# A change to a kernel

A Trainium2 kernel in raw Bass. Each change is traced through the code before it is run; then its result is given, and at the end why.

## The inputs

From the reference program:

~~~python
D_MODEL = 1024
BATCH = 1
SEQ = 512
DEPTH = 1
CHUNK = 64
ATTN_HEADS = 8
ATTN_KV_HEADS = 2
ATTN_GROUP = ATTN_HEADS // ATTN_KV_HEADS
HEAD_DIM = D_MODEL // 16
WINDOW = 128
WINDOW_CHUNKS = WINDOW // CHUNK
ROPE_THETA = 500000.0
ROT_DIM = HEAD_DIM // 4
ATTN_SCALE = 1.0 / math.sqrt(HEAD_DIM)
HGRN_HEADS = 4
HGRN_DK = 128
HGRN_DV = (D_MODEL // 2) // HGRN_HEADS
HGRN_CHUNK = CHUNK
ATTN_Q_W = ATTN_HEADS * HEAD_DIM
ATTN_KV_W = ATTN_KV_HEADS * HEAD_DIM
HGRN_K_W = HGRN_HEADS * HGRN_DK
HGRN_V_W = HGRN_HEADS * HGRN_DV
SPLITS = (ATTN_Q_W, ATTN_KV_W, ATTN_KV_W, HGRN_K_W, HGRN_K_W, HGRN_V_W, HGRN_V_W, D_MODEL, D_MODEL)
IN_WIDTH = sum(SPLITS)
PEER_HEADS = 8
PEER_NKEYS = 128
PEER_EXPERTS = PEER_NKEYS * PEER_NKEYS
PEER_QDIM = 256
PEER_HALF = PEER_QDIM // 2
PEER_TOPK = 16
PEER_BLOCK = 128
ALPHA = (2 * DEPTH) ** 0.25
BETA = (8 * DEPTH) ** -0.25
LN_EPS = 1e-5
RMS_EPS = 1e-6
NEG_INF = -1e30
kernel_name = "hybrid_swa_hgrn2_peer_deepnorm"
~~~

The reference program's inputs, by name, type and shape:

~~~text
x: float32 [1, 512, 1024]
positions: int32 [1, 512]
w_in: float32 [1, 1024, 4864]
attn_sinks: float32 [1, 8]
hgrn_lb: float32 [2, 512]
hgrn_norm_g: float32 [1, 128]
w_proj_attn: float32 [1, 512, 1024]
w_proj_hgrn: float32 [1, 512, 1024]
w_out: float32 [1, 1024, 1024]
ln1_g: float32 [1, 1024]
ln1_b: float32 [1, 1024]
peer_wq: float32 [1, 1024, 2048]
peer_keys: float32 [1, 2, 128, 128]
peer_u: float32 [1, 16384, 1024]
peer_v: float32 [1, 16384, 1024]
ln2_g: float32 [1, 1024]
ln2_b: float32 [1, 1024]
~~~

## The kernel

This version passes the check below. Parts that the changes do not touch are left out, as marked.

~~~python
import math
from contextlib import ExitStack
import concourse.bass as bass
from concourse import mybir
P = 128
F32 = mybir.dt.float32
U32 = mybir.dt.uint32
I32 = mybir.dt.int32
ALU = mybir.AluOpType
ACT = mybir.ActivationFunctionType
AX_X = mybir.AxisListType.X
S, D = 512, 1024
T = S // P
KC = D // P
CH = 64
NC = S // CH
HEADS, KVH, HD = 8, 2, 64
PAIRS = HEADS // 2
ROT = HD // 4
HALF = ROT // 2
HH, DK, DV = 4, 128, 128
TOKW = HEADS * HD + 2 * KVH * HD + 2 * HH * DV
# ... lines 23 to 26 left out
PH, NK, TOPK = 8, 128, 16
NE = PH * TOPK
HIGH = TOPK // 2
CAND = HIGH * TOPK + HIGH
SCALE = 1.0 / math.sqrt(HD)
NEG = -1e30
LOWEST = -3.0e38
ALPHA = 2.0 ** 0.25
LN_EPS = 1e-5
RMS_EPS = 1e-6
RING, ITEMW = 3, 2048
TW = 256
N_HQF, N_TOK, N_MIX, N_OUT, N_WQ = 4, TOKW // TW, 3 * KC // 2, D // TW, PH
TOK_EARLY = 5
I_TOK = N_HQF
I_MIX = I_TOK + N_TOK
I_OUT = I_MIX + N_MIX
I_WQ = I_OUT + N_OUT
ITEMS = I_WQ + N_WQ
KEPT = N_HQF
RINGED = ITEMS - KEPT
SLOTS = 12
GATHERED = (0, 1)
DENSE = (2, 3)
ND = len(DENSE) * P
EXPERTS = NK
RINGED_ACT = 32
BATCH = 8
SPILL = 64
FIRST = SPILL + RINGED_ACT
UBUFS, VBUFS = 4, 6
LAST = 4
GROUP = 32
GROUPS = ND // GROUP
QUAD = 4
QUADS = ND // QUAD
GBLK = 8
EXP1_AT = 24
EXP_AT = 49
TURN_AT = 51
SPREAD_AT, SPREAD_END = 52, 82
ROOT0_Q = 44
GELU1_AT = FIRST + 12
PAIR = 2
EARLY_ROWS, PAIR_ROWS, HALF_ROWS = 204, 7, 8
HOT_ROWS = 30
MID_ROWS = 314
ACT_BACK_LEAD = 12
AT_CUM, AT_SOFT, AT_HGRN, AT_SOFT2, AT_CAUSAL, AT_STATE, AT_REC, AT_MIX, PAIR_STEP = 44, 50, 52, 56, 64, 68, 76, 90, 16
ODD_STEP, AT_OUT, OUT_STEP, HGRN_STEP, STATE_STEP = 5, 152, 9, 3, 2
ROUTE_ROWS = 6
FG_HEAD, ROPE_HEAD = 4, 6
ROUTE_STEPS = 17
GELU_M = 5
ROPE, SOFT_ARG, V_ZERO, KQ = 1, 2, 3, 4
def rows_at(i):
    return min(4 * NE, MID_ROWS + int(3.2 * min(i, EXPERTS - FIRST)) + int(1.15 * max(0, i - EXPERTS + FIRST)))
NORM1_W = min(i for i in range(EXPERTS) if rows_at(i) == 4 * NE)
def quads_by(c):
    return min(QUADS, max(0, (c - SPREAD_AT + 1) * QUADS // (SPREAD_END - SPREAD_AT)))
def at_mix(m):
    return AT_MIX + PAIR_STEP * (m // 2) + ODD_STEP * (m % 2)
assert at_mix(GELU_M) <= NE < at_mix(GELU_M + 1)
PI2_A = 6.28125
PI2_B = math.floor((2 * math.pi - PI2_A) * 2 ** 19) / 2 ** 19
PI2_C = 2 * math.pi - PI2_A - PI2_B
MAGIC = 1.5 * 2 ** 23
class Front:
    def __init__(self, name, t0, nt, item0, sem):
        self.name, self.t0, self.nt, self.item0 = name, t0, nt, item0
        self.n, self.nc = nt * P, 2 * nt
        self.xT_in = sem(f"{name}_xT_in")
        self.x_in = sem(f"{name}_x_in")
        self.proj_done = sem(f"{name}_proj_done")
        self.proj_out = sem(f"{name}_proj_out")
        self.reached = sem(f"{name}_reached")
        self.qk_turned = sem(f"{name}_qk_turned")
        self.qk_out = sem(f"{name}_qk_out")
        self.score_done = sem(f"{name}_score_done")
        self.score_out = sem(f"{name}_score_out")
        self.soft_exp = sem(f"{name}_soft_exp")
# ... lines 108 to 145 left out
def build(nc, x, xT, w_items, keysT, pos, inv_freq, sinks, lb_logits, norm_g,
          ln1, ln2, ident_d, causal_d, chunk_d, iota_d, u_rows, v_rows, u_cols, v_cols, gates_d, act_d, out):
    with ExitStack() as ctx:
        def sb(name, shape, dt=F32):
            return ctx.enter_context(nc.sbuf_tensor(name, shape, dt))
        def sem(name):
            return ctx.enter_context(nc.semaphore(name))
        KB = 256
        arena = sb("arena", [P, 198 * KB])
        def view(kb, *dims, parts=P, dt=F32):
            n = 1
            for d in dims:
                n *= d
            a = arena[0:parts, int(kb * KB):int(kb * KB) + n]
            if dt != F32:
                a = a.bitcast(dt)
            if len(dims) == 1:
                return a
            names = "abcd"[:len(dims)]
            return a.rearrange(f"p ({' '.join(names)}) -> p {' '.join(names)}",
                               **{k: d for k, d in zip(names[1:], dims[1:])})
        rows = view(0, SLOTS, D)
        u_buf = view(48, UBUFS, KC, P)
        ring = view(64, RING, ITEMW)
        v_buf = [view(kb, D) for kb in (140, 144, 64, 68, 72, 76)]
        x1 = view(88, T, D)
        ln_gb = view(182, 2, D)
        acc = [view(190, D), x1[:, 0, :]]
# ... lines 174 to 180 left out
        act_ring = [act_batch[k // BATCH][:, k % BATCH, :] for k in range(RINGED_ACT)]
        stage = [view(148, EXPERTS, GROUP), view(64, EXPERTS, GROUP)]
        g_buf = [view(148 + 8 * k, GROUPS, GBLK, GROUP) for k in range(2)]
        hot = view(164, 2, 2 * QUAD, NK)
# ... lines 185 to 188 left out
        sci = view(179.5, PH, TOPK, dt=U32)
        half_i = view(177, 2, NE, dt=U32)
        half_f = view(180, 2, NE)
        half_t = view(177, NE)
        e12 = view(181, 2, NE)
        cand = view(172, PH // 2, CAND)
        onehot = view(164, 2, NE // 2, TOPK)
        kept = [view(kb, ITEMW) for kb in (116, 124, 132, 167)]
        cand0, onehot0 = view(164, 1, CAND), view(165, 2, TOPK, TOPK)
# ... lines 198 to 224 left out
        bank = ctx.enter_context(nc.psum_tensor("bank", [P, 8, 512], F32))
# ... lines 226 to 228 left out
        A = Front("a", 0, 1, 0, sem)
        B = Front("b", 1, T - 1, RINGED, sem)
# ... lines 231 to 242 left out
        row_used = sem("row_used")
        hid_ready = sem("hid_ready")
        gelu_done = sem("gelu_done")
        gate_arg = sem("gate_arg")
        gate_exp = sem("gate_exp")
        pick_ready = sem("pick_ready")
        pick_turned = sem("pick_turned")
        pick_out = sem("pick_out")
        hot_ready = sem("hot_ready")
        g_done = sem("g_done")
        g_out = sem("g_out")
        g_stored = [sem(f"g_stored{i}") for i in range(2)]
        g_in = [sem(f"g_in{i}") for i in range(2)]
        u_in = [sem(f"u_in{i}") for i in range(UBUFS)]
        v_in = [sem(f"v_in{i}") for i in range(VBUFS)]
        h_done = sem("h_done")
        act_done = sem("act_done")
        spilled = [sem(f"spilled{k}") for k in range(2)]
        act_back = [sem(f"act_back{k}") for k in range(2)]
        w_ready = sem("w_ready")
        o_done = sem("o_done")
        var2_ready = sem("var2_ready")
        std2_ready = sem("std2_ready")
        y2_ready = sem("y2_ready")
        out_done = [sem(f"out_done{k}") for k in range(2)]
        A.tok = view(0, 1, TOKW)
        A.HQ, A.HF, A.KH = (view(7 + 2 * k, HH, A.n) for k in range(3))
        A.SQ, A.BC = view(13, 2, A.n), view(14, 2, A.n)
        A.rot = view(15, 4, 1, HEADS + KVH, HALF)
        A.qT = view(17, A.nc, HEADS, CH, parts=HD)
        A.SC = view(21, A.nc, PAIRS, P)
        A.PT = view(25, A.nc, PAIRS, P)
        A.attnT, A.recT = view(29, PAIRS, A.n), view(31, HH, A.n)
        A.kendT, A.AT, A.otok = view(33, 1, HH, DK), view(35, 1, HH, P), view(37, 1, HH, DV)
        A.ST = [view(39, HH, DV), view(41, HH, DV), state_in[:, :, :]]
        A.mixT = view(43, KC, A.n)
        A.sig = view(47, 2, 2, A.n)
        A.osq = view(49, HH, DV)
        A.act_in = view(190, KC, A.n)
        A.qTp = view(140, 2 * PH, A.n)
        A.s12 = view(156, 1, 2 * PH * NK)
        B.HQ, B.HF = view(92, HH, B.n), view(98, HH, B.n)
        B.act_in = view(104, KC, B.n)
        B.tok = view(116, B.nt, TOKW)
        B.qTp = view(116, 2 * PH, B.n)
        B.rot = view(140, 4, B.nt, HEADS + KVH, HALF)
        B.qT = view(140, B.nc, HEADS, CH, parts=HD)
        B.PT = view(140, B.nc, PAIRS, P)
        B.SC = view(152, B.nc, PAIRS, P)
# ... lines 292 to 302 left out
        for F in (A, B):
            F.mx, F.snk, F.den = (mxb[:, k, 2 * F.t0:2 * F.t0 + F.nc, :] for k in range(3))
            F.decay = decayb[:, :, 2 * F.t0:2 * F.t0 + F.nc]
            F.rms = rmsb[:, F.t0:F.t0 + F.nt, :]
            F.x1 = x1[:, F.t0:F.t0 + F.nt, :]
            F.kT = F.tok[0:HD, :, K0 - KVH * P:K0].rearrange("p t (g k) -> p t g k", g=KVH)
            F.v_even, F.v_odd = F.tok[:, :, 0:KVH * HD], F.tok[:, :, KVH * HD:2 * KVH * HD]
        CONSTS = 11
        def chunk(i):
            return (SPILL + i) % EXPERTS
        def act_slot(i):
            return act_ring[(SPILL + i) % RINGED_ACT]
        def batch_spilled(eng, b):
            eng.wait_ge(spilled[b % 2], 16 * (b // 2 + 1))
        def out_units(F):
            return ([(k, t) for k in range(N_OUT - 2) for t in range(F.nt)]
                    + [(k, t) for t in range(F.nt) for k in range(N_OUT - 2, N_OUT)])
        def item(F, k):
            return kept[k] if k < KEPT else ring[:, (F.item0 + k - KEPT) % RING, :]
        def item_in(eng, F, k):
            if k < KEPT:
                eng.wait_ge(kept_in[k], 16)
            else:
                n = F.item0 + k - KEPT
                eng.wait_ge(w_in[n % RING], 16 * (n // RING + 1))
        def item_used(eng, F, k):
# ... lines 329 to 332 left out
            elif k < I_OUT:
                pair, part = (k - I_MIX) // 3, (k - I_MIX) % 3
                if part < 2:
                    eng.wait_ge(F.gate_done, 2 * pair + part + 1)
                else:
                    eng.wait_ge(F.mix_done, 2 * pair + 2)
            elif k < I_WQ:
                eng.wait_ge(F.y_done, out_units(F).index((k - I_OUT, F.nt - 1)) + 1)
            else:
                eng.wait_ge(F.pq_done, 2 * (k - I_WQ + 1))
        class Chain:
            def __init__(self, eng):
                self.eng, self.n = eng, 0
            def __call__(self, ins):
                ins.then_inc(step, 1)
                self.n += 1
                return ins
            def wait(self):
                self.eng.wait_ge(step, self.n)
            def gate(self):
                self.wait()
                self.eng.sem_inc(route_gate, 1)
        block = ctx.enter_context(nc.Block())
        @block.sync
        def _(sp):
            def load(F, k):
                if k < KEPT:
                    sp.dma_start(item(F, k), w_items[k]).then_inc(kept_in[k], 16)
                    return
                n = F.item0 + k - KEPT
                if n >= RING:
                    old = n - RING
                    item_used(sp, *((A, old + KEPT) if old < RINGED else (B, old - RINGED + KEPT)))
                sp.dma_start(item(F, k), w_items[k]).then_inc(w_in[n % RING], 16)
            def load_xT(F):
                sp.dma_start(F.act_in, xT.rearrange("(c p) t -> p c t", p=P)[:, :, F.t0 * P:(F.t0 + F.nt) * P]
                             ).then_inc(F.xT_in, 16)
            def load_x(F):
                sp.dma_start(F.x1, x.rearrange("(t p) d -> p t d", p=P)[:, F.t0:F.t0 + F.nt, :]).then_inc(F.x_in, 16)
            load_xT(A)
            load(A, 0)
# ... lines 374 to 397 left out
            def load_u(c):
                if c >= UBUFS:
                    sp.wait_ge(h_done, c - UBUFS + 1)
                sp.dma_start(u_buf[:, c % UBUFS, :, :], u_cols[c].rearrange("p (k e) -> p k e", k=KC)
                             ).then_inc(u_in[c % UBUFS], 16)
            def load_v(i):
                if i >= VBUFS:
                    sp.wait_ge(o_done, i - VBUFS + 1)
                sp.dma_start(v_buf[i % VBUFS], v_cols[chunk(i)]).then_inc(v_in[i % VBUFS], 16)
            def load_gates(b):
                if b >= 2:
                    sp.wait_ge(w_ready, GBLK * (b - 1))
                src = gates_d.rearrange("g p (b n) -> b p g n", b=EXPERTS // GBLK)
                sp.dma_start(g_buf[b % 2].rearrange("p g c t -> p g (c t)"), src[chunk(b * GBLK) // GBLK]
                             ).then_inc(g_in[b % 2], 16)
            def spill(b):
                sp.wait_ge(act_done, BATCH * (b + 1))
                if b >= 2:
                    batch_spilled(sp, b - 2)
                sp.dma_start(act_d[b], act_batch[b % len(act_batch)].rearrange("p c t -> p (c t)")
                             ).then_inc(spilled[b % 2], 16)
            def load_act(b):
                first = EXPERTS - SPILL + BATCH * b
                sp.wait_ge(o_done, first + BATCH - RINGED_ACT)
                if b >= 2:
                    sp.wait_ge(w_ready, first - BATCH)
                sp.dma_start(act_batch[(SPILL + first) // BATCH % len(act_batch)].rearrange("p c t -> p (c t)"), act_d[b]
                             ).then_inc(act_back[b % 2], 16)
            sp.wait_ge(B.pq_done, 2 * PH)
            for c in range(FIRST + UBUFS):
                load_u(c)
                b, late = divmod(c - BATCH - UBUFS, BATCH)
                if late == 0 and 0 <= b < SPILL // BATCH:
                    spill(b)
            sp.wait_ge(idx_ready, 2 * PH)
            for i in range(2):
                load_v(i)
            for k in range(2):
                sp.wait_ge(g_stored[k], 16 * (GROUPS // 2))
            load_gates(0)
            for i in range(2, VBUFS):
                load_v(i)
            load_gates(1)
            for k in range(2):
                batch_spilled(sp, SPILL // BATCH - 2 + k)
            for i in range(EXPERTS):
                if i + VBUFS < EXPERTS:
                    load_v(i + VBUFS)
                if FIRST + UBUFS + i < EXPERTS:
                    load_u(FIRST + UBUFS + i)
                if i % GBLK == GBLK // 2 and i // GBLK + 2 < EXPERTS // GBLK:
                    load_gates(i // GBLK + 2)
                b, late = divmod(i - (EXPERTS - SPILL - ACT_BACK_LEAD), BATCH)
                if late == 0 and 0 <= b < SPILL // BATCH:
                    load_act(b)
            for n, t in enumerate(DENSE):
                sp.wait_ge(y2_ready, len(GATHERED) + n + 1)
                sp.dma_start(out[t * P:(t + 1) * P, :], x1[:, t, :]).then_inc(out_done[1], 16)
            for k in range(2):
                sp.wait_ge(out_done[k], 32)
        @block.tensor
        def _(pe):
            mm = nc.tensor.matmul
            turn = nc.tensor.transpose
            def front(F, other=None):
                n, nt = F.n, F.nt
                pe.wait_ge(F.xT_in, 16)
                if other is not None:
                    pe.wait_ge(other.pq_out, 2 * PH)
                for b in range(2 * N_HQF):
                    item_in(pe, F, b // 2)
                    w = item(F, b // 2).rearrange("p (c n) -> p c n", c=KC)
                    if b >= 4:
                        pe.wait_ge(F.proj_out, b - 3)
                    for c in range(KC):
                        last = mm(bank[:, b % 4, 0:n], w[:, c, b % 2 * P:(b % 2 + 1) * P], F.act_in[:, c, :],
                                  start=c == 0, stop=c == KC - 1)
                    last.then_inc(F.proj_done, 1)
                def project_tok(k):
                    item_in(pe, F, I_TOK + k)
                    w = item(F, I_TOK + k).rearrange("p (c n) -> p c n", c=KC)
                    for t in range(nt):
                        b = 2 * N_HQF + k * nt + t
                        pe.wait_ge(F.proj_out, b - 3)
                        for c in range(KC):
                            last = mm(bank[:, b % 4, 0:TW], F.act_in[:, c, t * P:(t + 1) * P], w[:, c, :],
                                      start=c == 0, stop=c == KC - 1)
                        last.then_inc(F.proj_done, 1)
# ... lines 486 to 491 left out
                for t in range(nt):
                    for part in range(3):
                        u = 3 * t + part
                        if u >= 4:
                            pe.wait_ge(F.qk_out, u - 3)
                        for k in range(4 if part < 2 else 2):
                            h = 4 * part + k
                            last = turn(bank[0:HD, 4 + u % 4, k * P:(k + 1) * P],
# ... lines 500 to 502 left out
                for c in range(F.nc):
                    if c >= 4:
                        pe.wait_ge(F.score_out, c - 3)
                    for j in range(PAIRS):
# ... lines 507 to 509 left out
                        if c % 2:
                            last = mm(o, q, F.kT[:, c // 2, g, :], start=True, stop=True)
                        else:
                            last = mm(o[:, 0:CH], q, F.kT[:, c // 2, g, 0:CH], start=True, stop=True)
                            if c or F.t0:
                                before = F.kT[:, c // 2 - 1, g, CH:P] if c else k_last[:, g, :]
                                last = mm(o[:, CH:P], q, before, start=True, stop=True)
                    last.then_inc(F.score_done, 1)
                for k in range(TOK_EARLY, N_TOK):
                    project_tok(k)
                def turn_weights(c):
                    pe.wait_ge(F.soft_done, c + 1)
                    if c >= 2:
                        pe.wait_ge(F.w_outT, c - 1)
                    for j in range(PAIRS):
                        last = turn(bank[:, 4 + c % 2, j * P:(j + 1) * P], F.SC[:, c, j, :], ident[:, :])
                    last.then_inc(F.w_turned, 1)
                def times_v(c):
# ... lines 528 to 530 left out
                    for j in range(PAIRS):
# ... lines 532 to 534 left out
                        for hh in range(2):
                            o = bank[hh * HD:(hh + 1) * HD, 6 + c % 2, j * CH:(j + 1) * CH]
                            p = F.PT[:, c, j, hh * CH:(hh + 1) * CH]
                            if c % 2:
                                last = mm(o, F.tok[:, c // 2, vc], p, start=True, stop=True)
                            else:
                                first = c == 0 and F.t0 == 0
                                last = mm(o, F.v_even[:, c // 2, vz], p, start=True, stop=first)
                                if not first:
                                    before = F.v_odd[:, c // 2 - 1, vz] if c else v_last[:, vz]
                                    last = mm(o, before, p, start=False, stop=True)
                    last.then_inc(F.av_done, 1)
# ... lines 547 to 568 left out
                def chunk_kv(c):
                    if c >= states:
                        return
                    t, cc = c // 2, c % 2
                    pe.wait_ge(F.kend_out, t + 1)
                    if c >= 2:
                        pe.wait_ge(F.state_ready, c)
                    for h in range(HH):
                        last = mm(bank[:, c % 2, h * DV:(h + 1) * DV], F.kendT[cc * CH:(cc + 1) * CH, t, h, :],
                                  F.tok[cc * CH:(cc + 1) * CH, t, I0 + h * DV:I0 + (h + 1) * DV], start=True, stop=True)
                    last.then_inc(F.kv_done, 1)
# ... lines 580 to 593 left out
                def turn_rec(t):
                    pe.wait_ge(F.rec_ready, t + 1)
                    if t >= 2:
                        pe.wait_ge(F.rec_out, t - 1)
                    for h in range(HH):
                        last = turn(bank[:, 6 + t % 2, h * P:(h + 1) * P], F.otok[:, t, h, :], ident[:, :])
                    last.then_inc(F.rec_turned, 1)
# ... lines 601 to 606 left out
                def gates(m):
                    k = I_MIX + 3 * (m // 2) + m % 2
                    item_in(pe, F, k)
                    w = item(F, k).rearrange("p (c n) -> p c n", n=P)
                    if m >= 2:
                        pe.wait_ge(F.mix_out, m - 1)
                    b = 4 * (m % 2)
                    for g in range(2):
                        for c in range(KC):
                            last = mm(bank[:, b + g, 0:n], w[:, g * KC + c, :], F.act_in[:, c, :],
                                      start=c == 0, stop=c == KC - 1)
                    last.then_inc(F.gate_done, 1)
                def branches(m):
                    k = I_MIX + 3 * (m // 2) + 2
                    item_in(pe, F, k)
                    w = item(F, k).rearrange("p (m c n) -> p m c n", m=2, n=P)
                    b = 4 * (m % 2)
                    for j in range(PAIRS):
                        mm(bank[:, b + 2, 0:n], w[:, m % 2, j, :], F.attnT[:, j, :], start=j == 0, stop=j == PAIRS - 1)
                    for h in range(HH):
                        last = mm(bank[:, b + 3, 0:n], w[:, m % 2, PAIRS + h, :], F.recT[:, h, :],
                                  start=h == 0, stop=h == HH - 1)
                    last.then_inc(F.mix_done, 1)
# ... lines 630 to 661 left out
                def key_scores(h):
                    pe.wait_ge(F.pq_out, 2 * h + 2)
                    for t in range(nt):
                        u = h * nt + t
                        if u >= 4:
                            pe.wait_ge(F.ks_out, u - 3)
                        for half in range(2):
                            last = mm(bank[:, 4 + u % 4, half * NK:(half + 1) * NK],
                                      F.qTp[:, 2 * h + half, t * P:(t + 1) * P], keys[:, half, :], start=True, stop=True)
                        last.then_inc(F.ks_done, 1)
# ... lines 672 to 689 left out
            def hidden(c):
                pe.wait_ge(u_in[c % UBUFS], 16 * (c // UBUFS + 1))
                if c >= 2:
                    pe.wait_ge(act_done, c - 1)
                for k in range(KC):
                    last = mm(bank[:, 4 + c % 2, 0:ND], u_buf[:, c % UBUFS, k, :], B.act_in[:, k, B.n - ND:B.n],
                              start=k == 0, stop=k == KC - 1)
                last.then_inc(h_done, 1)
            def picks(d):
                pe.wait_ge(pick_ready, d + 1)
                flat = gate_w[:, d, :, :].rearrange("p h k -> p (h k)")
                for j, src in enumerate((e12d[d][:, 0, :], e12d[d][:, 1, :], flat)):
                    last = turn(bank[:, 6 + d, j * P:(j + 1) * P], src, ident[:, :])
                last.then_inc(pick_turned, 1)
            def spread(q):
                pe.wait_ge(hot_ready, q + 1)
                if q >= 2:
                    pe.wait_ge(g_out, q - 1)
                for j in range(QUAD):
                    last = mm(bank[:, 6 + q % 2, j * NK:(j + 1) * NK], hot[:, q % 2, j, :], hot[:, q % 2, QUAD + j, :],
                              start=True, stop=True)
                last.then_inc(g_done, 1)
            def sums(i, n):
                for half in range(2):
                    last = mm(bank[:, 2 * n + half, :], act_slot(i)[:, n * P:(n + 1) * P],
                              v_buf[i % VBUFS][:, half * 512:(half + 1) * 512],
                              start=i == 0, stop=i == EXPERTS - 1, skip_group_check=True)
                return last
            def combine(i):
                pe.wait_ge(w_ready, i + 1)
                pe.wait_ge(v_in[i % VBUFS], 16 * (i // VBUFS + 1))
                sums(i, 0)
                sums(i, 1).then_inc(o_done, 1)
            def combine_last():
                for i in range(EXPERTS - LAST, EXPERTS):
                    pe.wait_ge(w_ready, i + 1)
                    pe.wait_ge(v_in[i % VBUFS], 16 * (i // VBUFS + 1))
                    last = sums(i, 0)
                last.then_inc(o_done, 1)
                for i in range(EXPERTS - LAST, EXPERTS):
                    last = sums(i, 1)
                last.then_inc(o_done, 1)
            for c in range(FIRST):
# ... lines 733 to 735 left out
                if c == SPREAD_AT:
                    pe.wait_ge(pick_out, 2 * len(DENSE))
                hidden(c)
                for q in range(quads_by(c - 1), quads_by(c)):
# ... lines 740 to 746 left out
        def _(act):
            fn = nc.scalar.activation
            def front(F):
# ... lines 750 to 754 left out
                def copy_tok(k):
                    for t in range(nt):
                        b = 2 * N_HQF + k * nt + t
                        act.wait_ge(F.proj_done, b + 1)
                        fn(F.tok[:, t, k * TW:(k + 1) * TW], bank[:, b % 4, 0:TW],
                           ACT.Copy if k * TW < G0 else ACT.Silu).then_inc(F.proj_out, 1)
                if F is A:
                    act.wait_ge(setup_arg, 1)
# ... lines 763 to 790 left out
                def decays(h):
                    act.wait_ge(F.bcum_ready, h + 1)
                    fn(F.SQ[:, h % 2, :], F.BC[:, h % 2, :], ACT.Exp).then_inc(F.hgrn_exp, 1)
                    fn(F.HF[:, h, :], F.HF[:, h, :], ACT.Exp).then_inc(F.hgrn_exp, 1)
                    act.wait_ge(F.hgrn_exp, 3 * h + 2)
                    fn(F.BC[:, h % 2, :], F.BC[:, h % 2, :], ACT.Exp, scale=-1.0).then_inc(F.hgrn_exp, 1)
# ... lines 797 to 814 left out
                def copy_wT(c):
                    act.wait_ge(F.w_turned, c + 1)
                    fn(F.PT[:, c, :, :], bank[:, 4 + c % 2, :].rearrange("p (j k) -> p j k", j=PAIRS),
                       ACT.Copy).then_inc(F.w_outT, 1)
# ... lines 819 to 849 left out
                def copy_x1(u):
                    act.wait_ge(F.x1_turned, u + 1)
                    fn(F.act_in[:, u % 2 * 4:u % 2 * 4 + 4, u // 2 * P:(u // 2 + 1) * P],
                       bank[:, 4 + u % 4, :].rearrange("p (c k) -> p c k", c=4), ACT.Copy).then_inc(F.x1_out, 1)
# ... lines 854 to 858 left out
                def copy_scores(h):
                    for t in range(nt):
                        u = h * nt + t
                        act.wait_ge(F.ks_done, u + 1)
                        fn(F.s12[:, t, h * 2 * NK:(h + 1) * 2 * NK], bank[:, 4 + u % 4, 0:2 * NK], ACT.Copy).then_inc(F.ks_out, 1)
                for h in range(PH):
# ... lines 865 to 867 left out
                    if h != 1:
                        copy_scores(max(h - 1, 0))
                copy_scores(PH - 1)
            front(A)
            front(B)
            def gelu(c):
                act.wait_ge(h_done, c + 1)
                if c >= FIRST:
                    act.wait_ge(o_done, c - FIRST + 1)
                elif c >= RINGED_ACT and c % BATCH == 0:
                    batch_spilled(act, (c - RINGED_ACT) // BATCH)
                fn(act_ring[c % RINGED_ACT], bank[:, 4 + c % 2, 0:ND], ACT.Gelu).then_inc(act_done, 1)
            def gate_exps(d):
                act.wait_ge(gate_arg, d + 1)
                fn(gate_w[:, d, :, :], gate_w[:, d, :, :], ACT.Exp).then_inc(gate_exp, 1)
            def copy_picks(d):
                act.wait_ge(pick_turned, d + 1)
                fn(idxT[d], bank[:, 6 + d, 0:2 * P].rearrange("p (k t) -> p k t", k=2), ACT.Copy).then_inc(pick_out, 1)
                fn(gT[d], bank[:, 6 + d, 2 * P:3 * P], ACT.Copy).then_inc(pick_out, 1)
            def copy_gates(q):
                act.wait_ge(g_done, q + 1)
                g, k = divmod(q, GROUP // QUAD)
                if g >= 2 and k == 0:
                    act.wait_ge(g_stored[g % 2], 16 * (g // 2))
                fn(stage[g % 2][:, :, k * QUAD:(k + 1) * QUAD].rearrange("p e t -> p t e"),
                   bank[:, 6 + q % 2, :].rearrange("p (t e) -> p t e", t=QUAD), ACT.Copy).then_inc(g_out, 1)
                if k == GROUP // QUAD - 1:
                    act.wait_ge(g_out, q + 1)
                    nc.scalar.dma_start(gates_d[g], stage[g % 2].rearrange("p e t -> p (e t)")).then_inc(g_stored[g % 2], 16)
            def root(n):
                act.wait_ge(var2_ready, n + 1)
                fn(rstd[:, :], rstd[:, :], ACT.Sqrt).then_inc(std2_ready, 1)
            def hid_gelu(n):
                act.wait_ge(hid_ready, n + 2)
                part = hid[:, n * (NE // 2):(n + 1) * (NE // 2)]
                fn(part, part, ACT.Gelu).then_inc(gelu_done, 1)
            for c in range(FIRST):
                if c == EXP1_AT:
                    act.wait_ge(gexp_arg, 2)
                    fn(gexp, gexp, ACT.Exp).then_inc(gexp_done, 1)
                if c == EXP_AT:
                    gate_exps(0)
                    gate_exps(1)
                if c == TURN_AT:
                    copy_picks(0)
                    copy_picks(1)
                gelu(c)
                for q in range(quads_by(c - 1), quads_by(c)):
                    copy_gates(q)
                    if q == ROOT0_Q:
                        root(0)
            for c in range(FIRST, EXPERTS):
                gelu(c)
                if c == GELU1_AT:
                    hid_gelu(0)
            hid_gelu(1)
            for n in range(1, T):
                root(n)
        @block.vector
        def _(dve):
            v = nc.vector
            ch = Chain(dve)
            def steps(*ins, fill=None):
                for x in ins:
                    ch(x())
                if fill:
                    fill()
                ch.wait()
            dve.wait_ge(consts_in, 16 * CONSTS)
            steps(lambda: v.tensor_tensor(lbm[:, :], lbl[:, 0, :], lbl[:, 1, :], ALU.max),
                  lambda: v.tensor_copy(pos_f[:, :], pos_i[:, :]),
                  lambda: v.memset(v_last[0:CH, :], 0.0))
            v.tensor_tensor(lbl[:, :, :], lbl[:, :, :], lbm[:, :].unsqueeze(1).to_broadcast([P, 2, HH]), ALU.subtract).then_inc(setup_arg, 1)
            steps(lambda: v.tensor_tensor(ang[:, :, :], pos_f[:, :].unsqueeze(2).to_broadcast([P, T, HALF]),
                                          freq[:, :].unsqueeze(1).to_broadcast([P, T, HALF]), ALU.mult))
            steps(lambda: v.tensor_scalar(turns[:, :, :], ang[:, :, :], 1.0 / (2 * math.pi), None, ALU.mult))
            steps(lambda: v.tensor_scalar(turns[:, :, :], turns[:, :, :], MAGIC, None, ALU.add))
            steps(lambda: v.tensor_scalar(turns[:, :, :], turns[:, :, :], MAGIC, None, ALU.subtract))
            for part in (PI2_A, PI2_B, PI2_C):
                steps(lambda: v.scalar_tensor_tensor(out=ang[:, :, :], in0=turns[:, :, :], scalar=-part,
                                                     in1=ang[:, :, :], op0=ALU.mult, op1=ALU.add))
            steps(lambda: v.tensor_scalar(trig[:, 1, :, :], ang[:, :, :], 3.1415925, -3.1415925, ALU.min, ALU.max))
            steps(lambda: v.tensor_scalar(trig[:, 0, :, :], trig[:, 1, :, :], -1.0, None, ALU.mult))
            steps(lambda: v.tensor_tensor(trig[:, 0, :, :], trig[:, 0, :, :], trig[:, 1, :, :], ALU.min))
            steps(lambda: v.tensor_scalar(trig[:, 0, :, :], trig[:, 0, :, :], math.pi / 2, None, ALU.add))
            dve.sem_inc(setup_arg, 1)
# ... lines 954 to 958 left out
            def rows_until(q):
                while done[0] < q:
                    r = done[0]
                    s, t, k = r % SLOTS, r // (2 * NE), r % NE
                    if r % (2 * NE) < NE:
                        if t and k == NE // 2:
                            dve.wait_ge(row_used, r)
                            dve.sem_inc(hid_ready, 1)
                        dve.wait_ge(landed[s // 2], 32 * (r // SLOTS + 1))
                        v.tensor_tensor_reduce(rows[:, s, :], rows[:, s, :], x1[:, t, :], 1.0, 0.0,
                                               ALU.mult, ALU.add, hid[:, k:k + 1]).then_inc(row_used, 1)
                    else:
                        if k == 0:
                            dve.wait_ge(row_used, r)
                            dve.sem_inc(hid_ready, 1)
                            dve.wait_ge(gexp_done, t + 1)
                            normalise(gexp)
                            weights(t + 1, slice(0, NE // 2 if t else NE))
                            steps(lambda: v.tensor_scalar(acc[t], x1[:, t, :], ALPHA, None, ALU.mult))
                        if t and k == NE // 2:
                            weights(t + 2, slice(NE // 2, NE))
                        dve.wait_ge(landed[s // 2], 32 * (r // SLOTS + 1))
                        dve.wait_ge(row_used, r)
                        v.scalar_tensor_tensor(out=acc[t], in0=rows[:, s, :], scalar=wv[:, k:k + 1], in1=acc[t],
                                               op0=ALU.mult, op1=ALU.add).then_inc(row_used, 1)
                    done[0] += 1
            done = [0]
            def forget_gates(F):
                dve.wait_ge(F.proj_out, 4 if F is A else 2 * KEPT)
                for h in range(HH):
                    ch(v.tensor_scalar(F.HF[:, h, :], F.HF[:, h, :], omlb[:, h:h + 1], lbv[:, h:h + 1], ALU.mult, ALU.add))
                ch.wait()
                for h in range(HH):
                    v.tensor_scalar(F.KH[:, h, :], F.HF[:, h, :], -1.0, 1.0, ALU.mult, ALU.add).then_inc(F.fg_ready, 1)
# ... lines 993 to 1010 left out
                def cumulate(h):
                    dve.wait_ge(F.hgrn_ln, h + 1)
                    steps(lambda: v.tensor_tensor_scan(F.BC[:, h % 2, :], chunk_mask[:, 0:n], F.HF[:, h, :], 0.0,
                                                       ALU.mult, ALU.add))
                    bc, hf = (z.rearrange("p (c l) -> p c l", l=CH) for z in (F.BC[:, h % 2, :], F.HF[:, h, :]))
                    v.tensor_tensor(hf, bc[:, :, CH - 1:CH].to_broadcast([P, nch, CH]), bc,
                                    ALU.subtract).then_inc(F.bcum_ready, 1)
                def decayed(h):
                    dve.wait_ge(F.hgrn_exp, 3 * h + 1)
                    ch(v.tensor_tensor(F.HQ[:, h, :], F.HQ[:, h, :], F.SQ[:, h % 2, :], ALU.mult))
                    ch(v.tensor_copy(F.decay[:, h, :], F.SQ[:, h % 2, :].rearrange("p (c l) -> p c l", l=CH)[:, :, CH - 1]))
                    dve.wait_ge(F.hgrn_exp, 3 * h + 2)
                    ch(v.tensor_tensor(F.HF[:, h, :], F.HF[:, h, :], F.KH[:, h, :], ALU.mult))
                    ch.wait()
                    dve.wait_ge(F.hgrn_exp, 3 * h + 3)
                    steps(lambda: v.tensor_tensor(F.KH[:, h, :], F.KH[:, h, :], F.BC[:, h % 2, :], ALU.mult))
# ... lines 1027 to 1075 left out
                def state(c):
                    dve.wait_ge(F.kv_done, c + 1)
                    dve.wait_ge(F.state_ready, c + 1)
                    for h in range(HH):
                        last = v.scalar_tensor_tensor(out=F.ST[c + 1][:, h, :], in0=F.ST[c][:, h, :],
                                                      scalar=F.decay[:, h, c:c + 1],
                                                      in1=bank[:, c % 2, h * DV:(h + 1) * DV], op0=ALU.mult, op1=ALU.add)
                    last.then_inc(F.state_ready, 1)
# ... lines 1084 to 1123 left out
            def norm_stats(src, var_ready):
                for n in range(2):
                    ch(v.bn_stats(stats[:, n, :], src[:, n * 512:(n + 1) * 512]))
                ch.gate()
                steps(lambda: v.bn_aggr(mv[:, :], stats[:, :, :]))
                v.tensor_scalar(rstd[:, :], mv[:, 1:2], LN_EPS, None, ALU.add).then_inc(var_ready, 1)
            def norm_scale(t, src, dst, std_ready, ready):
                dve.wait_ge(std_ready, t + 1)
                steps(lambda: v.reciprocal(rstd[:, :], rstd[:, :]))
                steps(lambda: v.tensor_scalar(dst, src, mv[:, 0:1], rstd[:, 0:1], ALU.subtract, ALU.mult))
                steps(lambda: v.tensor_tensor(dst, dst, ln_gb[:, 0, :], ALU.mult))
                v.tensor_tensor(dst, dst, ln_gb[:, 1, :], ALU.add).then_inc(ready, 1)
                dve.wait_ge(ready, t + 1)
            def layer_norm(t, src, dst, var_ready, std_ready, ready):
                norm_stats(src, var_ready)
                norm_scale(t, src, dst, std_ready, ready)
# ... lines 1140 to 1195 left out
            def softmax_arg():
                v.tensor_tensor(gexp, sco, sco[:, :, 0:1].to_broadcast([P, PH, TOPK]), ALU.subtract).then_inc(gexp_arg, 1)
            def route_part(t, part, parts, e12, store, first, more):
                nh = PH // parts
                h0 = part * nh
                dve.wait_ge(B.ks_out, (h0 + nh - 1) * B.nt + t - B.t0 + 1)
                dve.sem_inc(route_gate, 1)
                fills = [0]
                def fill():
                    fills[0] += 1
                    rows_until(first + more * fills[0] // ROUTE_STEPS)
                route(range(h0, h0 + nh), lambda b: B.s12[:, t - B.t0, (2 * h0 + b) * NK:(2 * h0 + b + 1) * NK],
                      cand[:, 0:nh, :], onehot[:, :, 0:nh * TOPK, :], e12, store, fill)
                rows_until(first + more)
            def weights(n, part):
                dve.wait_ge(gelu_done, n)
                steps(lambda: v.tensor_tensor(wv[:, part], hid[:, part], gexp.rearrange("p h k -> p (h k)")[:, part], ALU.mult))
            def normalise(g):
                steps(lambda: v.tensor_reduce(gsum, g, AX_X, ALU.add))
                steps(lambda: v.reciprocal(gsum, gsum))
                steps(lambda: v.tensor_tensor(g, g, gsum.unsqueeze(2).to_broadcast([P, PH, TOPK]), ALU.mult))
            def gate_args(d):
                v.tensor_tensor(gate_w[:, d, :, :], sco, sco[:, :, 0:1].to_broadcast([P, PH, TOPK]),
                                ALU.subtract).then_inc(gate_arg, 1)
            def gate_weights(d):
                dve.wait_ge(gate_exp, d + 1)
                normalise(gate_w[:, d, :, :])
                dve.sem_inc(pick_ready, 1)
# ... lines 1224 to 1236 left out
            def weigh(i):
                if i < EXPERTS - SPILL:
                    dve.wait_ge(act_done, SPILL + i + 1)
                else:
                    b = (i - (EXPERTS - SPILL)) // BATCH
                    dve.wait_ge(act_back[b % 2], 16 * (b // 2 + 1))
                b = i // GBLK
                if i % GBLK == 0:
                    dve.wait_ge(g_in[b % 2], 16 * (b // 2 + 1))
                a = act_slot(i).rearrange("p (g t) -> p g t", g=GROUPS)
                v.tensor_tensor(a, a, g_buf[b % 2][:, :, i % GBLK, :], ALU.mult).then_inc(w_ready, 1)
            def second_norm(n, y):
                dve.sem_inc(route_gate, 1)
                layer_norm(n, y, y, var2_ready, std2_ready, y2_ready)
            def dense_norm(n, t):
                dve.wait_ge(o_done, EXPERTS - LAST + n + 1)
                for half in range(2):
                    xs = x1[:, t, half * 512:(half + 1) * 512]
                    ch(v.scalar_tensor_tensor(out=xs, in0=xs, scalar=ALPHA, in1=bank[:, 2 * n + half, :],
                                              op0=ALU.mult, op1=ALU.add))
                ch.wait()
                second_norm(len(GATHERED) + n, x1[:, t, :])
            forget_gates(A)
            rotate(A)
# ... lines 1261 to 1265 left out
                def fill():
                    fills[0] += 1
                    rows_until(ROUTE_ROWS * (h - 1) + ROUTE_ROWS * fills[0] // ROUTE_STEPS)
                def store(ei):
                    v.tensor_copy(eidx[:, 0, ei], e12[:, 0, ei]).then_inc(idx_ready, 1)
# ... lines 1271 to 1281 left out
            def store1(ei):
                v.tensor_copy(eidx[:, 1, ei], e12[:, 0, ei]).then_inc(idx_ready, PAIR)
            first = EARLY_ROWS
            for part in range(PH // PAIR):
                route_part(GATHERED[1], part, PH // PAIR, e12, store1, first, PAIR_ROWS)
                first += PAIR_ROWS
            softmax_arg()
            dve.wait_ge(idx_ready, 2 * PH)
            for d, t in enumerate(DENSE):
                for half in range(2):
                    route_part(t, half, 2, e12d[d], None, first, HALF_ROWS)
                    first += HALF_ROWS
                gate_args(d)
            for d in range(len(DENSE)):
                gate_weights(d)
            rows_until(2 * NE)
            dve.wait_ge(row_used, 2 * NE)
            dve.wait_ge(ln_in, 64)
            dve.sem_inc(route_gate, 1)
            one_hots(0, first)
            norm_stats(acc[0], var2_ready)
            one_hots(1, first)
            norm_scale(0, acc[0], acc[0], std2_ready, y2_ready)
            rows_until(MID_ROWS)
            for i in range(EXPERTS):
                weigh(i)
                rows_until(rows_at(i))
                if i == NORM1_W:
                    dve.wait_ge(row_used, 4 * NE)
                    second_norm(1, acc[1])
            for n, t in enumerate(DENSE):
                dense_norm(n, t)
        @block.gpsimd
        def _(pool):
            for t in GATHERED:
                for phase, table in enumerate((u_rows, v_rows)):
                    for k in range(NE):
                        r = (2 * t + phase) * NE + k
                        if phase == 0 and k % TOPK == 0:
                            pool.wait_ge(idx_ready, PH * t + k // TOPK + 1)
                        if r >= SLOTS and r % 2 == 0:
                            pool.wait_ge(row_used, r - SLOTS + 2)
                        pool.indirect_dma_start(rows[:, r % SLOTS, :], None, table,
                                                bass.IndirectOffsetOnAxis(eidx[:, t, k:k + 1], 0)
                                                ).then_inc(landed[r % SLOTS // 2], 16)
            for t in GATHERED:
                pool.wait_ge(y2_ready, t + 1)
                pool.dma_start(out[t * P:(t + 1) * P, :], acc[t]).then_inc(out_done[0], 16)
def kernel(**inputs):
    import numpy as np
    import concourse.bacc as bacc
    from concourse.bass_utils import run_bass_kernel_spmd
    nc = bacc.Bacc("TRN2", target_bir_lowering=False, num_devices=1)
    arrays = {}
    def dram(name, a):
        a = np.ascontiguousarray(a)
        arrays[name] = a
        return nc.dram_tensor(name, a.shape, mybir.dt.from_np(a.dtype), kind="ExternalInput").ap()
    def get(name):
        return np.asarray(inputs[name])
    def blocks(w, n):
        return w.reshape(w.shape[0] // P, P, n, w.shape[1] // n).transpose(2, 1, 0, 3).reshape(n, P, -1)
    x = get("x")[0]
    u, w = get("peer_u")[0], get("peer_v")[0]
    w_in = get("w_in")[0]
    widths = (HEADS * HD, KVH * HD, KVH * HD, HH * DK, HH * DK, HH * DV, HH * DV, D, D)
    q, k, v, hq, hf, hi, hg, ga, gh = np.split(w_in, np.cumsum(widths)[:-1], axis=1)
    gates = [blocks(w, KC) for w in (ga, gh)]
    branch = [blocks(get(n)[0], KC) for n in ("w_proj_attn", "w_proj_hgrn")]
    mix = []
    for m in range(0, KC, 2):
        mix += [np.concatenate([g[k] for g in gates], axis=1) for k in (m, m + 1)]
        mix.append(np.concatenate([w[k] for k in (m, m + 1) for w in branch], axis=1))
    items = np.concatenate([blocks(np.concatenate([hf, hq], axis=1), N_HQF),
                            blocks(np.concatenate([q, k, v, hi, hg], axis=1), N_TOK), np.stack(mix),
                            blocks(get("w_out")[0], N_OUT), blocks(get("peer_wq")[0], N_WQ)])
    causal = np.kron(np.eye(2, dtype=np.uint32), np.triu(np.ones((CH, CH), np.uint32)))
    chunk = np.tile((np.arange((T - 1) * P) % CH != 0).astype(np.float32), (P, 1))
    freq = (np.float32(500000.0) ** (-np.arange(0, ROT, 2, dtype=np.float32) / np.float32(ROT))).astype(np.float32)
    args = [
        dram("x_d", x), dram("xT_d", x.T),
        dram("w_items_d", items),
        dram("keysT_d", get("peer_keys")[0].transpose(2, 0, 1)),
        dram("pos_d", get("positions")[0].reshape(T, P).T),
        dram("freq_d", freq),
        dram("sinks_d", get("attn_sinks")[0].reshape(PAIRS, 2).T),
        dram("lb_d", get("hgrn_lb").reshape(2, HH, DK).transpose(2, 0, 1)),
        dram("norm_g_d", get("hgrn_norm_g")[0]),
        dram("ln1_d", np.stack([get("ln1_g")[0], get("ln1_b")[0]])),
        dram("ln2_d", np.stack([get("ln2_g")[0], get("ln2_b")[0]])),
        dram("ident_d", np.eye(P, dtype=np.float32)), dram("causal_d", causal), dram("chunk_d", chunk),
        dram("iota_d", np.tile(np.arange(NK, dtype=np.float32), (P, 1))),
        dram("u_d", u), dram("v_d", w),
        dram("u_cols_d", u.reshape(NK, NK, KC, P).transpose(1, 3, 2, 0).reshape(NK, P, KC * P)),
        dram("v_cols_d", w.reshape(NK, NK, D).transpose(1, 0, 2)),
        nc.dram_tensor("gates_d", (GROUPS, P, EXPERTS * GROUP), F32, kind="Internal").ap(),
        nc.dram_tensor("act_d", (SPILL // BATCH, P, BATCH * ND), F32, kind="Internal").ap(),
    ]
    out = nc.dram_tensor("out_d", (S, D), F32, kind="ExternalOutput").ap()
    build(nc, *args, out)
    r = run_bass_kernel_spmd(nc, [arrays], core_ids=[0])
    return r.results[0]["out_d"].reshape(1, S, D)
~~~

## The check

Each version is built for the chip and then run in the instruction-level simulator with its race detector on. The run must end, and the outputs must be finite and agree with the reference within bounds. A version can fail by a data race, a semaphore race, a deadlock, NaN or inf, wrong values, a read of memory that it has not written, or a refusal by the build. The simulator fills memory that was never written with NaN and refuses most reads of bytes that still belong to an earlier tile.

## Change 1, to the kernel above

~~~diff
--- before.py
+++ after.py
@@ -52,7 +52,7 @@
 EXPERTS = NK
 RINGED_ACT = 32
 BATCH = 8
-SPILL = 64
+SPILL = 96
 FIRST = SPILL + RINGED_ACT
 UBUFS, VBUFS = 4, 6
 LAST = 4
@@ -62,15 +62,15 @@
 QUADS = ND // QUAD
 GBLK = 8
 EXP1_AT = 24
-EXP_AT = 49
-TURN_AT = 51
-SPREAD_AT, SPREAD_END = 52, 82
+EXP_AT = 50
+TURN_AT = 52
+SPREAD_AT, SPREAD_END = 56, 114
 ROOT0_Q = 44
-GELU1_AT = FIRST + 12
+GELU1_AT = 112
 PAIR = 2
 EARLY_ROWS, PAIR_ROWS, HALF_ROWS = 204, 7, 8
-HOT_ROWS = 30
-MID_ROWS = 314
+HOT_ROWS = 96
+MID_ROWS = 390
 ACT_BACK_LEAD = 12
 AT_CUM, AT_SOFT, AT_HGRN, AT_SOFT2, AT_CAUSAL, AT_STATE, AT_REC, AT_MIX, PAIR_STEP = 44, 50, 52, 56, 64, 68, 76, 90, 16
 ODD_STEP, AT_OUT, OUT_STEP, HGRN_STEP, STATE_STEP = 5, 152, 9, 3, 2
@@ -80,7 +80,7 @@
 GELU_M = 5
 ROPE, SOFT_ARG, V_ZERO, KQ = 1, 2, 3, 4
 def rows_at(i):
-    return min(4 * NE, MID_ROWS + int(3.2 * min(i, EXPERTS - FIRST)) + int(1.15 * max(0, i - EXPERTS + FIRST)))
+    return min(4 * NE, MID_ROWS + int(3.2 * min(i, EXPERTS - FIRST)) + int(1.0 * max(0, i - EXPERTS + FIRST)))
 NORM1_W = min(i for i in range(EXPERTS) if rows_at(i) == 4 * NE)
 def quads_by(c):
     return min(QUADS, max(0, (c - SPREAD_AT + 1) * QUADS // (SPREAD_END - SPREAD_AT)))
@@ -264,7 +264,7 @@
         var2_ready = sem("var2_ready")
         std2_ready = sem("std2_ready")
         y2_ready = sem("y2_ready")
-        out_done = [sem(f"out_done{k}") for k in range(2)]
+        out_done = sem("out_done")
         A.tok = view(0, 1, TOKW)
         A.HQ, A.HF, A.KH = (view(7 + 2 * k, HH, A.n) for k in range(3))
         A.SQ, A.BC = view(13, 2, A.n), view(14, 2, A.n)
@@ -424,7 +424,7 @@
                 sp.dma_start(act_batch[(SPILL + first) // BATCH % len(act_batch)].rearrange("p c t -> p (c t)"), act_d[b]
                              ).then_inc(act_back[b % 2], 16)
             sp.wait_ge(B.pq_done, 2 * PH)
-            for c in range(FIRST + UBUFS):
+            for c in range(EXPERTS):
                 load_u(c)
                 b, late = divmod(c - BATCH - UBUFS, BATCH)
                 if late == 0 and 0 <= b < SPILL // BATCH:
@@ -452,9 +452,8 @@
                     load_act(b)
             for n, t in enumerate(DENSE):
                 sp.wait_ge(y2_ready, len(GATHERED) + n + 1)
-                sp.dma_start(out[t * P:(t + 1) * P, :], x1[:, t, :]).then_inc(out_done[1], 16)
-            for k in range(2):
-                sp.wait_ge(out_done[k], 32)
+                sp.dma_start(out[t * P:(t + 1) * P, :], x1[:, t, :]).then_inc(out_done, 16)
+            sp.wait_ge(out_done, 16 * T)
         @block.tensor
         def _(pe):
             mm = nc.tensor.matmul
@@ -916,8 +915,6 @@
                     copy_gates(q)
                     if q == ROOT0_Q:
                         root(0)
-            for c in range(FIRST, EXPERTS):
-                gelu(c)
                 if c == GELU1_AT:
                     hid_gelu(0)
             hid_gelu(1)
@@ -1326,7 +1323,7 @@
                                                 ).then_inc(landed[r % SLOTS // 2], 16)
             for t in GATHERED:
                 pool.wait_ge(y2_ready, t + 1)
-                pool.dma_start(out[t * P:(t + 1) * P, :], acc[t]).then_inc(out_done[0], 16)
+                pool.dma_start(out[t * P:(t + 1) * P, :], acc[t]).then_inc(out_done, 16)
 def kernel(**inputs):
     import numpy as np
     import concourse.bacc as bacc
~~~

### Trace

1. Hunks in order.
 - `SPILL` 64→96, so `FIRST` 96→128 = `EXPERTS`. Touches `chunk`, `act_slot`, `act_d`, `spilled`, `act_back`.
 - `EXP_AT`, `TURN_AT`, `SPREAD_AT/END` = 50, 52, 56, 114; `GELU1_AT` = 112. Touches the order on act and PE, banks 4 to 7.
 - `HOT_ROWS` 96, `MID_ROWS` 390, slope 1.0 in `rows_at`. Touches DVE row scheduling and `NORM1_W`.
 - `out_done`: two semaphores become one; both SP stores, both Pool stores and the final wait use it.
 - SP's u loop runs `range(EXPERTS)`.
 - Act loses the loop over `range(FIRST, EXPERTS)`; `hid_gelu(0)` enters the first loop.

2. Spilling. SP runs `load_u(c)` for c = 0..127, then `spill(b)` when c-12 = 8b. That gives b = 0 at c = 12, b = 6 at c = 60, b = 11 at c = 100, so all 12 batches are issued. `act_d` has `SPILL // BATCH` = 12 entries. On act, `gelu(32)` waits for batch 0, `gelu(72)` for batch 5, `gelu(120)` for (120-32)//8 = 11. `gelu(120)` writes slot 24, which batch 11 (11%4 = 3, slots 24..31) held. Can SP and act block each other? `spill(b)` needs `act_done` 8b+8 and follows `load_u(12+8b)`, which needs `h_done` 8b+9; `hidden(8b+8)` needs only `act_done` 8b+7. The Gelu that waits for batch b is number 8b+32, later than all of these. No cycle.

3. u loads. The old bound `FIRST + UBUFS` would be 132 here; 128 stops at `u_cols[127]`. The later `if FIRST + UBUFS + i < EXPERTS` is never true, so each chunk is loaded once. `u_in[c%4]` is waited at 16*(c//4+1), and `load_u(c)` first waits for `h_done` c-3.

4. Consuming order. `chunk(0)` = 96, `chunk(31)` = 127, `chunk(32)` = 0, `chunk(127)` = 95. `act_slot(i)` is slot i%32. `weigh(0)` waits for `act_done` 97, and chunk 96 was written by `gelu(96)` into slot 0. `weigh(31)` waits for 128. Gates: `chunk(8b)//8` = (12+b)%16, and 96 is a multiple of 8, so blocks stay aligned.

5. Restoring. `load_act(b)` has `first` = 32+8b, destination batch (16+b)%4 = b%4, source chunks 8b..8b+7, which match i = 32+8b onward. It waits for `o_done` 8b+8, the end of the last uses of those slots (i = 8b..8b+7). SP issues it at i = 20+8b: b = 0 at 20, b = 11 at 108. There `load_v(26+8b)`, where it exists, has already required `o_done` 21+8b. For b ≥ 2 it also waits for `w_ready` 24+8b. `weigh(23+8b)` uses `act_back` of batch b-2 and gate block b+2, both issued earlier. `load_gates(b+4)` in the same trip has the same threshold. Waiting for batch b-2 to be weighed also prevents two loads in flight on one `act_back` semaphore. The wait on batches 10 and 11 before the main loop orders the DRAM writes before the reads.

6. Spread. `QUADS` = 64. `quads_by(55)` = 0, `quads_by(56)` = 64//58 = 1, `quads_by(112)` = 62, `quads_by(113)` = 64. Every quad falls inside c < 128, first after `pick_out` at c = 56. Act performs two groups' stores per `stage` reuse with the `g_stored` wait; SP reads `gates_d` only after both semaphores reach 64. Those waits come after the whole u loop, and nothing in that loop waits for v or gates.

7. Exponentials and picks. Act does `gate_exps` before `gelu(50)` and `copy_picks` before `gelu(52)`, the old spacing of two. PE's lines 733 to 735 are left out, so where `picks` is called is not visible. DVE reaches `gate_args` and `gate_weights` by row 204+28+32 = 264 without needing the later Gelu.

8. Question: can DVE at row 384 deadlock against the moved `hid_gelu(0)`? `rows_until(390)` now runs before `weigh(0)`. At r = 384 DVE raises `hid_ready` to 3, then `weights(2, ...)` waits for `gelu_done` 2. Act gives that after c = 112, having waited for `hid_ready` 2, which DVE raises at r = 320. The body of `one_hots` is left out; from `first` = 264 and `HOT_ROWS` = 96 the intended end is 360, below 384. Suppose instead that row 320 comes only after all quads: PE needs `g_out` 62 for `spread(63)`, and act has copied q = 0..61 by the end of c = 112. `hidden(113)` needs `act_done` 112, also met. So DVE can finish the hot tiles and pass 320 while act waits. No step of act, PE or SP up to c = 112 needs `weigh`. The wait closes.

9. Second half. `hid_gelu(1)` follows `gelu(127)` and needs `hid_ready` 3, raised before DVE's wait for 2. `weights(3, ...)` at r = 448 falls at i = 58, since `rows_at(i)` = 390+i. Columns 64..127 of `hid` are distinct from the first half being weighed. `gelu_done` 1 for tile 0 must come from left-out act code, which the diff does not touch.

10. Earlier row work. At r = 384 `acc[1]` overwrites `x1[:, 0, :]`; its tile-0 dot reads ended at r = 127 and the copy into `acc[0]` at r = 128, and DVE waited for `row_used` 384. `wv` was last read by row 255. `norm_scale(0)` precedes `rows_until(390)` and awaits `root(0)` at q = 44, which needs only `norm_stats`, issued between the two `one_hots`.

11. `NORM1_W`: 390+i = 512 at i = 122, below 128. `second_norm(1)` needs `root(1)`, which act reaches after `hid_gelu(1)`. All 512 rows are then done, and `row_used` is awaited.

12. Removed act loop. `range(128, 128)` is empty, and its `o_done` wait in `gelu` guarded only c ≥ `FIRST`. PE's lines 740 to 746 are left out; the visible `FIRST` leaves no hidden chunk after the first loop. `hidden` stays two banks deep with `act_done` c-1, while `sums` uses banks 0 to 3.

13. `out_done`. SP adds 2×16 and Pool 2×16, on different queues with no mutual order. Can the wait pass early or be met by different sets? `sp.wait_ge(out_done, 16 * T)` asks for 64, the sum of all four. The Trainium skill warns of partial counts on a shared semaphore; only the full total is awaited here, so no subset satisfies it. It also asks for multiples of 16, and that holds. It does not say that a software and a hardware DMA queue may not raise one semaphore. This remains the least certain builder question.

14. Weighing. The riskiest access is `load_act` refilling ring slots in place; `sp.wait_ge(o_done, first + BATCH - RINGED_ACT)` closes it. The riskiest wait is `gelu_done` at row 384, closed by `hid_ready` being raised at row 320 and by act reaching c = 112 without `weigh`. The shared `out_done` is met only by its full total. No fault follows from the printed lines; the forecast is a pass, with the residue on the left-out PE loop and the mixed-queue semaphore.

Verdict before the run: it passes the check (chance of passing: 77 in 100).

### Result

The version failed with a semaphore race.

~~~text
SemaphoreRace: SP (I-805) increments semaphore 254:out_done from 32 to 48 and is not ordered after Pool (I-11647)'s wait for it >= 32, which can be met by Pool (I-11631) (incremented it to 16), Pool (I-11633) (incremented it to 32) and also by Pool (I-11633) (incremented it to 32) and this update: on hardware the wait may pass after either.
~~~

## Why change 1 failed

Another version passed the same check. Against the failing version:

~~~diff
--- before.py
+++ after.py
@@ -450,9 +450,9 @@
                 b, late = divmod(i - (EXPERTS - SPILL - ACT_BACK_LEAD), BATCH)
                 if late == 0 and 0 <= b < SPILL // BATCH:
                     load_act(b)
-            for n, t in enumerate(DENSE):
-                sp.wait_ge(y2_ready, len(GATHERED) + n + 1)
-                sp.dma_start(out[t * P:(t + 1) * P, :], x1[:, t, :]).then_inc(out_done, 16)
+            for n, t in enumerate(GATHERED + DENSE):
+                sp.wait_ge(y2_ready, n + 1)
+                sp.dma_start(out[t * P:(t + 1) * P, :], acc[t] if t in GATHERED else x1[:, t, :]).then_inc(out_done, 16)
             sp.wait_ge(out_done, 16 * T)
         @block.tensor
         def _(pe):
@@ -1321,9 +1321,6 @@
                         pool.indirect_dma_start(rows[:, r % SLOTS, :], None, table,
                                                 bass.IndirectOffsetOnAxis(eidx[:, t, k:k + 1], 0)
                                                 ).then_inc(landed[r % SLOTS // 2], 16)
-            for t in GATHERED:
-                pool.wait_ge(y2_ready, t + 1)
-                pool.dma_start(out[t * P:(t + 1) * P, :], acc[t]).then_inc(out_done, 16)
 def kernel(**inputs):
     import numpy as np
     import concourse.bacc as bacc
~~~

The change merges `out_done[0]` and `out_done[1]` into one `out_done`. Pool's two stores and SP's two stores, each `.then_inc(out_done, 16)`, now raise the same semaphore from two engines.

The message counts Pool (I-11631) to 16, Pool (I-11633) to 32, and SP (I-805) from 32 to 48. It objects that Pool (I-11647)'s wait for >= 32 can be met by both Pool stores or by one Pool store plus SP's. No printed line makes Pool wait on `out_done`: `sp.wait_ge(out_done, 16 * T)` is SP's and asks 64. I-11647 is therefore likely a wait the builder adds at the end of Pool's stream for Pool's own two DMAs. SP waits only for `y2_ready`, so nothing orders its increment after that wait or after the two Pool increments that the wait counted.

The rule comes from the message: when a wait can already be met by other increments, a further increment that could also help to meet it must be ordered after that wait or after the increments that the wait counted.

The repair's first hunk issues all four stores from SP, the second deletes Pool's stores. Pool then raises `out_done` nowhere, which removes the second producer rather than hiding it.

On a chip, the ambiguous count is real, since the Trainium skill says DMAs sharing a semaphore can fill each other's count. But SP's wait for 64 needs all four stores, so whether an early pass of Pool's wait harms anything is unclear (not run).

The trace in hindsight. Step 13 went wrong. It asked "can the wait pass early or be met by different sets?" and answered for SP's wait alone: "only the full total is awaited here, so no subset satisfies it". That arithmetic holds for 64, yet it assumed without checking that no other wait on `out_done` exists and that a mixed count matters only for a printed wait.

The printed signs were there: Pool and SP both increment one semaphore, only `y2_ready` gates either, and the passing kernel kept `out_done[0]` for Pool and `out_done[1]` for SP. That split protected the same stores before. The wait itself at Pool is not printed, so its value of 32 could not be read off.

Step 5 says `load_v(26+8b)` required `o_done` 21+8b: at i = 20+8b the load is v 26+8b, which waits for 26+8b-6+1 = 21+8b, so that count holds. Step 9 is off by one, without bearing on the result: `rows_until(q)` runs rows below q, and `rows_at(58)` = 448, so row 448 runs at i = 59, not 58. Step 14 named the mixed-queue semaphore as residue, but as a wait "met only by its full total".

To carry over. When a change merges per-engine DMA completion semaphores into one, check the increments of the engines against each other, not just the final full-total wait; an engine may also wait for its own share.
